# A change to a kernel

A Trainium2 kernel in raw Bass. Each change is traced through the code before it is run; then its result is given, and at the end why.

## The inputs

From the reference program:

~~~python
D_MODEL = 2048
BATCH = 1
SEQ = 256
DEPTH = 1
DEC_BATCH = 8
DEC_SEQ = 1
PAST_LEN = 2048
PAGE_SIZE = 128
N_META = 16
N_HEADS = 8
DK = D_MODEL // 16
DV = D_MODEL // N_HEADS
D_CONV = D_MODEL
CONV_W = 3
D_FF = 11 * D_MODEL // 4
CHUNK = 128
EPS = 1e-6
D_IN_PROJ = 4 * D_CONV + 2 * N_HEADS * DK + 3 * N_HEADS * DV + 2 * N_HEADS
kernel_name = 'hybrid_shortconv_mlstm_decoder_step'
_drawn_inputs = setup_inputs
def setup_inputs(seed: int = 0) -> dict:
    key = jax.random.key(seed)
    ks = jax.random.split(key, 20)
    def nrm(k, shape, scale):
        return jax.random.normal(k, shape, jnp.float32) * scale
    return {
        'x_prompt': nrm(ks[0], (BATCH, SEQ, D_MODEL), 1.0),
        'x_sample': nrm(ks[1], (DEC_BATCH, DEC_SEQ, D_MODEL), 1.0),
        'state_mlstm_C': nrm(ks[2], (DEPTH, DEC_BATCH, N_HEADS, DK, DV), DK ** -0.5),
        'state_mlstm_n': nrm(ks[3], (DEPTH, DEC_BATCH, N_HEADS, DK), DK ** -0.5),
        'state_mlstm_m': nrm(ks[4], (DEPTH, DEC_BATCH, N_HEADS), 1.0),
        'state_shortconv': nrm(ks[5], (DEPTH, DEC_BATCH, CONV_W - 1, D_CONV), 0.5),
        'state_ffnconv': nrm(ks[6], (DEPTH, DEC_BATCH, CONV_W - 1, 2 * D_FF), 0.5),
        'meta_tokens': nrm(ks[7], (N_META, D_MODEL), 1.0),
        'norm1_g': 1.0 + nrm(ks[8], (DEPTH, D_MODEL), 0.02),
        'w_in': nrm(ks[9], (DEPTH, D_MODEL, D_IN_PROJ), D_MODEL ** -0.5),
        'b_if': jnp.concatenate([nrm(ks[10], (DEPTH, N_HEADS), 0.1),
                                 3.0 + nrm(ks[11], (DEPTH, N_HEADS), 0.5)], axis=-1),
        'w_shortconv': nrm(ks[12], (DEPTH, CONV_W, D_CONV), CONV_W ** -0.5),
        'w_out': nrm(ks[13], (DEPTH, D_MODEL, D_MODEL), D_MODEL ** -0.5),
        'norm2_g': 1.0 + nrm(ks[14], (DEPTH, D_MODEL), 0.02),
        'w_up': nrm(ks[15], (DEPTH, D_MODEL, 2 * D_FF), D_MODEL ** -0.5),
        'w_ffconv': nrm(ks[16], (DEPTH, CONV_W, 2 * D_FF), CONV_W ** -0.5),
        'w_down': nrm(ks[17], (DEPTH, D_FF, D_MODEL), D_FF ** -0.5),
        'norm_f_g': 1.0 + nrm(ks[18], (D_MODEL,), 0.02),
    }
def setup_inputs(seed=0):
    import zlib
    import numpy as np
    out = dict(_drawn_inputs(seed))
    spreads = {}
    factors = {'norm2_g': 2.904, 'norm_f_g': 2.826}
    for name, (base, spread) in spreads.items():
        noise = np.random.default_rng([zlib.crc32(name.encode()), seed]).standard_normal(out[name].shape)
        drawn = base * np.exp(spread * noise) if base else spread * noise
        out[name] = __import__('jax').numpy.asarray(drawn.astype(out[name].dtype))
    for name, factor in factors.items():
        out[name] = (out[name] * factor).astype(out[name].dtype)
    return out
~~~

## The kernel

This version passes the check below. Parts that the changes do not touch are left out, as marked.

~~~python
import numpy as np
import concourse.bass as bass
from concourse import mybir
from contextlib import ExitStack
def hybrid_decoder_step(nc, ins, outs, scratch_rows, scratch_v, scratch_q):
    f32, f32r = mybir.dt.float32, mybir.dt.float32r
    ALU, ACT = mybir.AluOpType, mybir.ActivationFunctionType
    (x_prompt, x_sample, state_C, state_n, state_m, state_sconv, state_fconv, meta, norm1_g,
     w_in, b_if, w_sconv, w_out, norm2_g, w_up, w_fconv, w_down, norm_f_g) = ins
    (y_prompt, y_sample, p_C, p_n, p_m, p_sconv, p_fconv,
     s_C, s_n, s_m, s_sconv, s_fconv) = outs
    P = 128
    D = w_in.shape[1]
    NMETA = meta.shape[0]
    SEQ = x_prompt.shape[1]
    NS = x_sample.shape[0]
    H = state_C.shape[2]
# ... lines 18 to 22 left out
    FT = DFF // P
    TP = NMETA + SEQ
    NT = TP + NS
# ... lines 26 to 28 left out
    NCU = NT - C0
    NM = NT - M0
    PM = TP - M0
    NF = NT - NMETA
    T2 = TP - 2 * P
    TL = NT - 2 * P
# ... lines 35 to 44 left out
    JG = DK // GS
    QC = DV + 8
    WARM = 5
    PB = 6 * KT + CW * 2 * FT + 8
# ... lines 49 to 55 stand in the diff
    HEAD_U = 32
    U_B = H * HEAD_U
    U_C = U_B + 2 * KT
    U_CH = 4 * FC + 3 * KT
    S_B = U_B // 2
# ... lines 61 to 67 stand in the diff
    WG = W2 + T2
    WN = WG + 3
    GF = 32
    GR = GF + H
    ctx = ExitStack()
    with ctx:
        def sb(name, shape, dt=f32):
            return ctx.enter_context(nc.sbuf_tensor(name, shape, dt))
        def sem(name):
            return ctx.enter_context(nc.semaphore(name))
        xres = sb("xres", [P, KT, NT])
        xh = sb("xh", [P, KT, NT], f32r)
        xl = sb("xl", [P, KT, NT], f32r)
# ... lines 81 to 84 left out
        ones = sb("ones", [P, P])
        vecs = sb("vecs", [P, 6 * KT + CW * 2 * FT])
        rbc = sb("rbc", [P, NT])
        pre_s = sb("pre_s", [P, KT, NS])
        pre_f = sb("pre_f", [P, 2 * FT, NS])
        n_new = sb("n_new", [P, NS, H])
# ... lines 91 to 94 left out
        scn = sb("scn", [P, 2 * P + NS * H])
# ... lines 96 to 98 left out
        m_last = sb("m_last", [H, NS + 1])
# ... lines 100 to 103 left out
        cursor = [0]
        def at(name, shape, dt=f32):
            size = int(np.prod(shape[1:])) * 4
            size = (size + 31) // 32 * 32
            t = nc.alloc_sbuf_tensor_at(name, shape, dt, offset=base + cursor[0])
            cursor[0] += size
            assert cursor[0] <= REGION, (name, cursor[0])
            return t
# ... lines 112 to 114 left out
        sample_0 = cursor[0]
# ... lines 116 to 119 left out
        qkd = at("qkd", [P, NS, 3])
        kv = at("kv", [P, 2, DV])
        assert cursor[0] <= sample_0 + NS * DV * 4
        cursor[0] = sample_0 + NS * DV * 4
        q_t = at("q_t", [P, NM])
        k_t = at("k_t", [P, NT])
# ... lines 126 to 132 stand in the diff
        rb = at("rb", [P, RW])
        den = at("den", [P, NM])
        rden = at("rden", [P, NM])
        h_t = at("h_t", [P, 2, NM])
# ... lines 137 to 147 left out
        so = at("so", [P, NM])
        sbm = at("sbm", [P, NM])
        a_gated = at("a_gated", [P, NM])
# ... lines 151 to 157 stand in the diff
        var_rows = at("var_rows", [6 * KT, P])
        wf_rows = at("wf_rows", [2 * FT, CW, P])
        sc_rows = at("sc_rows", [P, 2, P])
# ... lines 161 to 170 left out
        assert cursor[0] <= 2 * KT * NM * 4
        cursor[0] = 2 * KT * NM * 4
# ... lines 173 to 176 left out
        gex = at("gex", [GR, NT])
        assert cursor[0] <= 2 * KT * NM * 4 + 2 * NS * DV * 4
        cursor[0] = 2 * KT * NM * 4 + 2 * NS * DV * 4 + 22 * 1024
        sq_junk = at("sq_junk", [P, D])
        cursor[0] = 2 * KT * NM * 4 + 2 * NS * DV * 4 + 30 * 1024
        diag = at("diag", [P, 3, P])
        gz = at("gz", [GR, NT])
        gabs = at("gabs", [GR, NT])
        lf = at("lf", [H, NT])
        ig = gz[0:H, :]
        bcum = at("bcum", [H, TP])
        a_row = at("a_row", [H, TP])
        a_max = at("a_max", [H, TP])
        m_row = at("m_row", [H, TP])
        pre_exp = at("pre_exp", [H, PM + 3 * NS])
        rows = at("rows", [H, RW])
        mp = at("mp", [H, NS])
        lf_m = at("lf_m", [H, NS])
        ones_row = at("ones_row", [H, TP])
        cursor[0] = 2 * KT * NM * 4
# ... lines 197 to 214 left out
        cursor[0] = 0
        hl = at("hl", [P, FC, NF], f32r)
        cursor[0] = hh_b
        hh = at("hh", [P, FC, NF], f32r)
        yt = at("yt", [P, 2, D])
        cursor[0] = FC * NF * 4
        ys = at("ys", [NS, D])
        cursor[0] = cursor_co
        uo = at("uo", [2 * FT, NLAST, P])
        bank = [ctx.enter_context(nc.psum_tensor(f"strip{i}", [P, 512], f32)) for i in range(RING)]
        aux = [ctx.enter_context(nc.psum_tensor(f"aux{i}", [P, 512], f32)) for i in range(4)]
        unit_landed = [sem(f"unit_landed{i}") for i in range(RING)]
        hi_done = sem("hi_done")
        lo_done = sem("lo_done")
        unit_used = sem("unit_used")
        evacuated = sem("evacuated")
        norm_in, params_in, states_in, gates_in = sem("norm_in"), sem("params_in"), sem("states_in"), sem("gates_in")
        x_in = [sem(f"x_in{q}") for q in range(4)]
        ends_in = sem("ends_in")
        first_lo, mp_done, bias_done = sem("first_lo"), sem("mp_done"), sem("bias_done")
        fconv_in = sem("fconv_in")
        const_done = sem("const_done")
        norm_turned, params_turned, copied = sem("norm_turned"), sem("params_turned"), sem("copied")
        x_turned, x_copied, x_kept, xh_done, xl_done = (
            sem("x_turned"), sem("x_copied"), sem("x_kept"), sem("xh_done"), sem("xl_done"))
        gw_split, gz_done, scale_done, msq_clear, bias_in = (
            sem("gw_split"), sem("gz_done"), sem("scale_done"), sem("msq_clear"), sem("bias_in"))
        ssq_done, ms_done, rms_done, rtok_done, diag_done = (
            sem("ssq_done"), sem("ms_done"), sem("rms_done"), sem("rtok_done"), sem("diag_done"))
        r_spread, r_done = sem("r_spread"), sem("r_done")
        f_turned, g_step, g_act = sem("f_turned"), sem("g_step"), sem("g_act")
        s_step, a_turned, a3_done = sem("s_step"), sem("a_turned"), sem("a3_done")
        rows_done, rows_stored, rb_in = sem("rows_done"), sem("rows_stored"), sem("rb_in")
        pre_step = sem("pre_step")
        c_in, c_stored, vs_stored, vb_in, pc_stored = (
            sem("c_in"), sem("c_stored"), sem("vs_stored"), sem("vb_in"), sem("pc_stored"))
        arg_done, exp_done, masked, g3_done, p_done = (
# ... lines 252 to 259 stand in the diff
        dec_done, kv_ready, c_updated, sacc_step = sem("dec_done"), sem("kv_ready"), sem("c_updated"), sem("sacc_step")
        cu_done, conv_step, a_done, ag_done, p_gate, b_done, mixed, mix_split = (
            sem("cu_done"), sem("conv_step"), sem("a_done"), sem("ag_done"), sem("p_gate"),
            sem("b_done"), sem("mixed"), sem("mix_split"))
        sig_a, sig_o, sig_b = sem("sig_a"), sem("sig_o"), sem("sig_b")
        sq_done, acc_done, x2g_step, acc_clear = (
            sem("sq_done"), sem("acc_done"), sem("x2g_step"), sem("acc_clear"))
        last_turned, last_copied, r2_spread, r2_step, r2_root = (
            sem("last_turned"), sem("last_copied"), sem("r2_spread"), sem("r2_step"), sem("r2_root"))
        fconv_step, sig_f, gg_done, hid_done, hid_split = (
            sem("fconv_step"), sem("sig_f"), sem("gg_done"), sem("hid_done"), sem("hid_split"))
        x3_step, y_turned, y_copied, ssqf_done, rf_step, rf_root, y_done, y1_done = (
            sem("x3_step"), sem("y_turned"), sem("y_copied"), sem("ssqf_done"), sem("rf_step"),
            sem("rf_root"), sem("y_done"), sem("y1_done"))
        up_turned, up_copied = sem("up_turned"), sem("up_copied")
        last_stored, moved, stored = sem("last_stored"), sem("moved"), sem("stored")
# ... lines 276 to 281 left out
        def col(c, j):
            return vecs[:, bass.ds(c * KT + j, 1)]
# ... lines 284 to 352 left out
        def _(g):
# ... lines 354 to 383 left out
            for c in (0, 1):
                o = c * GF
                g.tensor_tensor(gwl[:, :, o:o + H], gw[:, :, c * H:(c + 1) * H], gwh[:, :, o:o + H].bitcast(f32),
                                ALU.subtract).then_inc(gw_split, 1)
# ... lines 388 to 396 left out
            g.memset(pt[:, :], 0.0).then_inc(const_done, 1)
            g.memset(v_tok[:, 0:2, :], 1.0).then_inc(const_done, 1)
            g.memset(v_tok[:, 2, :], 0.0).then_inc(const_done, 1)
            g.memset(kg[:, :, :], 0.0).then_inc(const_done, 1)
            g.wait_ge(const_done, 13)
            g.memset(v_tok[0:T2, 2, DV:DV + 1], 1.0).then_inc(const_done, 1)
            for c0, q0, s0, nr, nq in ((0, M0, 0, P, PM), (W1, P, P, P, PM - Q1), (W2, 2 * P, 2 * P, T2, T2)):
                g.affine_select(out=mask[0:nr, c0:c0 + nq], in_=mask[0:nr, c0:c0 + nq], compare_op=ALU.is_ge,
                                fill=0.0, base=q0 - s0, pattern=[[1, nq]], channel_multiplier=-1)\
                 .then_inc(const_done, 1)
            scv = scn[:, 0:2 * P].rearrange("p (b t j) -> p t j b", b=NS, t=CW - 1)
            g.wait_ge(copied, 3)
            def spread(lo, n):
                return vecs[:, lo:lo + n].unsqueeze(2).broadcast_to([P, n, NS])
# ... lines 411 to 414 left out
            g.tensor_tensor(pre_s[:, :, :], pre_s[:, :, :], ts, ALU.add).then_inc(pre_step, 1)
            def conv_state():
                g.wait_ge(copied, 6)
                fcv = fct[:, :, :, :].rearrange("p b t f -> p t f b")
                g.tensor_tensor(pre_f[:, :, :], fcv[:, 0], spread(6 * KT, 2 * FT), ALU.mult).then_inc(pre_step, 1)
                g.wait_ge(pre_step, 3)
                g.tensor_tensor(tmp_f[:, :, :], fcv[:, 1], spread(6 * KT + 2 * FT, 2 * FT), ALU.mult)\
                 .then_inc(pre_step, 1)
                g.wait_ge(pre_step, 5)
                g.tensor_tensor(pre_f[:, :, :], pre_f[:, :, :], tmp_f[:, :, :], ALU.add).then_inc(pre_step, 1)
            dec = rb[:, R_DEC:R_DEC + NS]
# ... lines 426 to 431 stand in the diff
                g.wait_ge(evacuated, out_of(s0 + 1))
# ... lines 433 to 449 stand in the diff
                        g.tensor_tensor(c_st[:, :, :], c_st[:, :, :], dec_p, ALU.mult)\
                         .then_inc(dec_done, 1)
                        g.wait_ge(dec_done, n + 1)
                        for jp in range(JG // 2):
# ... lines 454 to 456 left out
                            g.tensor_tensor(kv[:, :, :], vg[:, :].unsqueeze(1).broadcast_to([P, 2, DV]),
                                            kw_p.unsqueeze(2).broadcast_to([P, 2, DV]), ALU.mult).then_inc(kv_ready, 1)
                            g.wait_ge(kv_ready, n * (JG // 2) + (jp + 1))
                            g.tensor_tensor(c_st[:, 2 * jp:2 * jp + 2, :], c_st[:, 2 * jp:2 * jp + 2, :], kv[:, :, :],
                                            ALU.add).then_inc(c_updated, 1)
# ... lines 462 to 466 left out
                    g.tensor_tensor(a_gated[:, :], a_gated[:, :], sa[:, :], ALU.mult).then_inc(ag_done, 1)
                    g.wait_ge(sig_o, j + 1)
                    g.wait_ge(sig_b, j + 1)
# ... lines 470 to 476 stand in the diff
                    g.tensor_tensor(mx[:, :], a_gated[:, :], so[:, :], ALU.add).then_inc(mixed, 1)
            back(0, first=True)
            with g.Fori(1, H) as n:
                back(n)
            g.sem_inc(acc_done, 1)
            with g.Fori(0, KT) as m:
                g.wait_ge(sq_done, m + 2)
                g.wait_ge(acc_done, m + 1)
                g.tensor_tensor(acc[:, :], acc[:, :], sqs[:, :], ALU.add).then_inc(acc_done, 1)
# ... lines 486 to 495 left out
            with g.Fori(KT, 2 * KT) as m:
                g.wait_ge(sq_done, m + 2)
                g.wait_ge(acc_done, m + 1)
                g.tensor_tensor(acc[:, 0:NF], acc[:, 0:NF], sqs[:, 0:NF], ALU.add).then_inc(acc_done, 1)
        @block.scalar
        def _(act):
# ... lines 502 to 522 left out
            for k in range(KT):
# ... lines 524 to 526 left out
                if k % 2 == 1:
                    act.activation(xres[:, k, :], x_bank[k % 4][:, 0:NT], ACT.Copy).then_inc(x_copied, 1)
# ... lines 529 to 557 left out
            def front(n, first=False):
                for i in range(8):
# ... lines 560 to 573 left out
                    if first and i == 6:
                        act.wait_ge(s_step, 12)
                        act.activation(rows[:, R_EM:RW], pre_exp[:, :], ACT.Exp).then_inc(rows_done, 1)
# ... lines 577 to 589 left out
            def back(n, first=False, last=False):
                j0 = n * 2
                s0 = n * 16
                for i in range(8, HEAD_U):
# ... lines 594 to 597 left out
                    if i == 9:
                        act.wait_ge(arg_done, n + 1)
                        act.activation(wx[:, :], arg[:, :], ACT.Exp).then_inc(exp_done, 1)
# ... lines 601 to 610 left out
                        act.dma_start(scratch_v[bass.ds(n, 1), :].rearrange("a (b v) -> (a b) v", b=NS), v24[T2:T2 + NS, :])\
                           .then_inc(vs_stored, 16)
                    if i == 11:
                        act.wait_ge(qkd_turned, n + 1)
# ... lines 615 to 636 left out
                            act.wait_ge(evacuated, out_of(s0 + 9 + 6 * jj))
                            act.activation(sbm[:, :], gb[:, :], ACT.Sigmoid).then_inc(sig_b, 1)
                    if i == 22:
                        act.wait_ge(c_updated, n * (JG // 2) + JG // 2)
# ... lines 641 to 648 stand in the diff
            back(0, first=True)
            front(1)
            with act.Fori(1, H - 1) as n:
# ... lines 652 to 739 left out
        def _(v):
# ... lines 741 to 762 left out
            v.tensor_reduce(sel[:, :], ident[:, :].rearrange("p (g b) -> p b g", b=NS), mybir.AxisListType.X, ALU.add)\
             .then_inc(sel_done, 1)
            for k in range(KT):
                v.wait_ge(xh_done, k + 1)
                if k % 2 == 0:
                    v.tensor_copy(xres[:, k, :], x_bank[k % 4][:, 0:NT]).then_inc(x_kept, 1)
# ... lines 769 to 781 left out
            v.tensor_scalar(msq[:, 0:2], ssq[:, 0:2], 1.0 / D, EPS, ALU.mult, ALU.add).then_inc(ms_done, 1)
            v.tensor_scalar(msq[0:TL, 2:3], ssq[0:TL, 2:3], 1.0 / D, EPS, ALU.mult, ALU.add).then_inc(ms_done, 1)
# ... lines 784 to 790 left out
            def front(n, first=False):
                u0 = n * HEAD_U
                s0 = n * 16
                for i in range(8):
                    step(n, HEAD_U, 0, i)
                    if first and i == 3:
                        v.wait_ge(r_spread, 1)
                        v.tensor_copy(rbc[:, :], aux[3][:, 0:NT]).then_inc(r_done, 1)
                        v.wait_ge(r_done, 1)
                        v.wait_ge(gz_done, 1)
                        v.tensor_tensor(gz[:, :], aux[1][0:GR, 0:NT], rbc[0:GR, :], ALU.mult).then_inc(g_step, 1)
                        v.wait_ge(bias_done, 1)
                        v.wait_ge(g_step, 1)
                        v.tensor_scalar(gz[:, :], gz[:, :], b_col[:, :], None, ALU.add).then_inc(g_step, 1)
# ... lines 805 to 807 left out
                        take(u0 + 1, 0, q_t[:, :], M0, NM)
                    if first and i == 4:
                        v.wait_ge(g_act, 1)
                        v.tensor_scalar(gex[GF:GR, :], gex[GF:GR, :], 1.0, None, ALU.add).then_inc(g_step, 1)
                        v.wait_ge(g_act, 2)
                        v.scalar_tensor_tensor(out=lf[:, :], in0=gz[GF:GR, :], scalar=0.0, in1=gabs[GF:GR, :],
                                               op0=ALU.min, op1=ALU.subtract).then_inc(s_step, 1)
                        v.wait_ge(s_step, 1)
                        v.tensor_tensor_scan(bcum[:, :], ones_row[:, :], lf[:, 0:TP], 0.0, ALU.mult, ALU.add)\
                         .then_inc(s_step, 1)
                        v.wait_ge(s_step, 2)
                        v.tensor_tensor(a_row[:, :], ig[:, 0:TP], bcum[:, :], ALU.subtract).then_inc(s_step, 1)
# ... lines 820 to 823 left out
                        v.tensor_tensor(lf_m[:, :], lf[:, TP:NT], mp[:, :], ALU.add).then_inc(s_step, 1)
                        v.wait_ge(s_step, 5)
                        v.tensor_scalar(rows[:, 0:PM], a_max[:, M0:TP], -1.0, None, ALU.mult).then_inc(s_step, 1)
                        v.tensor_tensor(m_row[:, :], bcum[:, :], a_max[:, :], ALU.add).then_inc(s_step, 1)
# ... lines 828 to 838 stand in the diff
                        take(u0 + 1, 0, q_t[:, :], M0, NM)
                    if i == 3:
                        take(u0 + 3, 1, k_t[:, :], 0, NT)
                    if i == 5:
                        take(u0 + 5, 2, v_t[:, 0, :], 0, NT)
                    if first and i == 7:
                        v.wait_ge(a_turned, 1)
                        v.tensor_copy(a3[:, 0:2, :], aux[1][:, 0:2 * H].rearrange("p (j h) -> p j h", j=2))\
                         .then_inc(a3_done, 1)
                        v.tensor_copy(a3[0:T2, 2, :], aux[1][0:T2, 2 * H:3 * H]).then_inc(a3_done, 1)
# ... lines 849 to 855 stand in the diff
                hs = n * HST
                last = {9: (us, C0, NCU), 11: (cgs, C0, NCU), 13: (bs, M0, NM), 15: (ga, M0, NM), 17: (go, M0, NM),
                        19: (gb, M0, NM)}
                for i in range(8, HEAD_U):
                    k = 8 + (i - 8) % 12
                    if k in last:
                        out, c0, width = last[k]
                        take(u0 + i, i // 2 % RING, out[:, :], c0, width)
                    step(n, HEAD_U, 0, i)
                    if i == 8:
                        v.wait_ge(rb_in, n * 16 + 16)
                        for j, (c0, q0, nr, nq) in enumerate(((0, 0, P, PM), (W1, Q1, P, PM - Q1), (W2, Q2, T2, T2))):
                            v.tensor_scalar(arg[0:nr, c0:c0 + nq], rb[0:nr, q0:q0 + nq],
                                            a3[0:nr, j, bass.ds(n, 1)], 0.0, ALU.add, ALU.min)
                        v.tensor_scalar(arg[:, WG:WN], a3[:, :, bass.ds(n, 1)].rearrange("p j a -> p (j a)"),
                                        rb[:, PM - 1:PM], 0.0, ALU.add, ALU.min).then_inc(arg_done, 1)
                    if i == 10:
                        v.wait_ge(scores_done, n + 1)
                        v.wait_ge(masked, n + 1)
                        v.scalar_tensor_tensor(out=pt[:, 0:W2], in0=aux[0][:, 0:W2], scalar=KSCALE, in1=wx[:, 0:W2],
                                               op0=ALU.mult, op1=ALU.mult)
                        v.scalar_tensor_tensor(out=pt[0:T2, W2:WG], in0=aux[0][0:T2, W2:WG], scalar=KSCALE,
# ... lines 878 to 907 stand in the diff
                        v.wait_ge(c_updated, n * (JG // 2) + (jp + 1))
                        for a in range(2):
                            jg = 2 * jp + a
# ... lines 911 to 913 left out
                            else:
                                v.wait_ge(sacc_step, sa0 + (jg - 1))
                                v.scalar_tensor_tensor(out=sacc[:, a, :], in0=c_st[:, jg, :],
                                                       scalar=qkd_g[:, jg:jg + 1], in1=sacc[:, a, :],
                                                       op0=ALU.mult, op1=ALU.add).then_inc(sacc_step, 1)
                        if i == 19:
                            v.wait_ge(sacc_step, sa0 + JG)
                            v.tensor_tensor(sacc[:, 0, :], sacc[:, 0, :], sacc[:, 1, :], ALU.add).then_inc(sacc_step, 1)
                    if i == 18:
                        v.wait_ge(pc_done, n + 1)
# ... lines 924 to 940 stand in the diff
                        j = n * 2 + jj
                        k = i - 12 * jj
                        if k == 12:
                            v.wait_ge(cu_done, j + 1)
                            v.tensor_scalar(cu_last[:, :, bass.ds(j, 1)].rearrange("p t a -> p (t a)"), cu[:, NCU - NLAST:NCU],
# ... lines 946 to 948 left out
                            v.scalar_tensor_tensor(out=cv[:, 0:PM], in0=cu[:, 1:1 + PM], scalar=col(4, j), in1=cv[:, 0:PM],
                                                   op0=ALU.mult, op1=ALU.add).then_inc(conv_step, 1)
                            v.wait_ge(pre_step, 3)
                            v.tensor_tensor(cv[:, PM:NM], cv[:, PM:NM], pre_s[:, bass.ds(j, 1), :].rearrange("p a b -> p (a b)"),
                                            ALU.add).then_inc(conv_step, 1)
                            v.wait_ge(conv_step, j * 5 + 3)
                            v.scalar_tensor_tensor(out=cv[:, 0:PM], in0=cu[:, 0:PM], scalar=col(3, j), in1=cv[:, 0:PM],
                                                   op0=ALU.mult, op1=ALU.add).then_inc(conv_step, 1)
                        if (k == 24 and jj == 0) or (k == 19 and jj == 1):
                            v.wait_ge(mixed, j + 1)
                            v.tensor_scalar(mh[:, bass.ds(j, 1), :].rearrange("p a t -> p (a t)"), mx[:, :], 1.0, None,
                                            ALU.mult).then_inc(mix_split, 1)
                            v.wait_ge(mix_split, j * 2 + 1)
                            v.tensor_tensor(ml[:, bass.ds(j, 1), :].rearrange("p a t -> p (a t)"), mx[:, :],
                                            mh[:, bass.ds(j, 1), :].rearrange("p a t -> p (a t)").bitcast(f32),
                                            ALU.subtract).then_inc(mix_split, 1)
            front(0, first=True)
# ... lines 966 to 969 left out
            def tile_of(t, m, a, b):
                return t[:, bass.ds(m, 1), a:b].rearrange("p a t -> p (a t)")
# ... lines 972 to 974 left out
            with v.Fori(0, KT // 4) as n:
                for q in range(4):
# ... lines 977 to 987 left out
                    v.scalar_tensor_tensor(out=tile_of(xl, m, 0, NM), in0=x2s[:, :], scalar=col(1, m),
                                           in1=tile_of(xh, m, 0, NM).bitcast(f32), op0=ALU.mult,
                                           op1=ALU.subtract).then_inc(x2g_step, 1)
                    step(n, 8, U_B, 2 * q + 1)
            v.wait_ge(r2_spread, 1)
            v.tensor_scalar(rm2[:, :], aux[0][:, 0:NM], 1.0 / D, EPS, ALU.mult, ALU.add).then_inc(r2_step, 1)
# ... lines 994 to 1077 left out
        def _(pe):
# ... lines 1079 to 1087 left out
            def turn_x(lo, hi):
                for k in range(lo, hi):
# ... lines 1090 to 1093 left out
                    for j in range(3):
                        r = P if j < 2 else TL
                        mm = turn(x_bank[k % 4][:, j * P:j * P + r], x_tok[0:r, j, k * P:(k + 1) * P], r)
                    mm.then_inc(x_turned, 1)
            def first_hi(s, lo, hi):
                c0 = M0 if s == 0 else 0
# ... lines 1100 to 1107 left out
            def first_lo_part(s, h):
                c0 = M0 if s == 0 else 0
# ... lines 1110 to 1113 left out
                for k in range(KU):
                    mm = pe.matmul(bank[s][:, 0:NT - c0], w_lo[:, 2 * s + h, k * P:(k + 1) * P], xh[:, h * KU + k, c0:NT],
                                   start=False, stop=(h == 1 and k == KU - 1))
                return mm
            def gates(lo, hi):
                for k in range(lo, hi):
                    for t, (wt, xt) in enumerate(((gwh, xh), (gwh, xl), (gwl, xh))):
                        mm = pe.matmul(aux[1][0:GR, 0:NT], wt[:, k, :], xt[:, k, :], start=(k == 0 and t == 0),
# ... lines 1122 to 1153 left out
            def unit(u, slot, b, k0, kk, rh, rl, c0, c1, first, last, waits=()):
# ... lines 1155 to 1164 left out
                for k in range(kk):
                    w = slice(k * P, (k + 1) * P)
                    mm = pe.matmul(bank[b][:, 0:c1 - c0], w_lo[:, slot, w], rh[:, k0 + k, c0:c1],
                                   start=False, stop=(last and k == kk - 1))
                mm.then_inc(unit_used, 1)
            def strip(s, u, i, b, rh, rl, c0, c1, need=(), between=None):
                for h in range(2):
# ... lines 1172 to 1176 left out
                    unit(u + h, (i + h) % RING, b, h * KU, KU, rh, rl, c0, c1, h == 0, h == 1, waits)
# ... lines 1178 to 1182 left out
            def spread_r():
                pe.wait_ge(diag_done, 3)
                for j in range(3):
                    r = P if j < 2 else TL
                    mm = pe.matmul(aux[3][:, j * P:j * P + r], ones[0:r, :], diag[0:r, j, 0:r], start=True, stop=True)
                mm.then_inc(r_spread, 1)
            def front(n, first=False):
                for s in range(4):
# ... lines 1191 to 1193 left out
                    if first and s == 2:
# ... lines 1195 to 1197 left out
                        for t in range(8):
                            mm = turn(aux[2 + t // 4][:, (t % 4) * P:(t % 4 + 1) * P], fc_rows[:, t, :], P)
                            if t % 4 == 3:
                                mm.then_inc(f_turned, 1)
                        for t in range(3):
                            mm = turn(aux[0][:, t * P:(t + 1) * P], fc_rows[:, 8 + t, :], P)
                        mm.then_inc(f_turned, 1)
                    if first and s == 3:
                        pe.wait_ge(r_done, 1)
                        pe.wait_ge(s_step, 3)
                        for j in range(3):
                            r = P if j < 2 else T2
                            mm = turn(aux[1][0:r, j * H:(j + 1) * H], a_row[:, j * P:j * P + r], H)
                        mm.then_inc(a_turned, 1)
            def back(n):
                for s in range(4, 16):
                    wide = (s - 4) % 6 < 2
                    mix_strip(n, s, C0 if wide else M0, NT)
                    if s == 4:
                        pe.wait_ge(evacuated, out_of(n * 16 + 3))
                        for c0, k0, nr, q0, nq in ((0, 0, P, 0, PM), (W1, P, P, Q1, PM - Q1), (W2, 2 * P, T2, Q2, T2)):
                            mm = pe.matmul(aux[0][0:nr, c0:c0 + nq], k_t[:, k0:k0 + nr], q_t[:, q0:q0 + nq],
                                           start=True, stop=True)
                        mm.then_inc(scores_done, 1)
# ... lines 1222 to 1225 left out
                        for w in range(2):
                            turn(aux[2][0:T2 + NS, (2 + w) * P:(3 + w) * P], v_t[:, w, 2 * P:NT], P)
                        turn(aux[3][0:T2, 0:P], k_t[:, 2 * P:TP], P).then_inc(kv_turned, 1)
                    if s == 5:
                        pe.wait_ge(kv_done, n + 1)
                        pe.wait_ge(qkd_done, n * 3 + 3)
                        turn(aux[3][0:3 * NS, QC:QC + P], qkd[:, :, :].rearrange("p b t -> p (b t)"), P)\
                            .then_inc(qkd_turned, 1)
# ... lines 1234 to 1250 stand in the diff
                            mm = pe.matmul(aux[0][:, PM + w * NS:PM + (w + 1) * NS], sacc[:, 0, w * P:(w + 1) * P],
                                           sel[:, :], start=True, stop=True)
                        mm.then_inc(sample_done, 1)
            front(0, first=True)
# ... lines 1255 to 1262 left out
            out_strip(0, 0, tiles_ready(mix_split, 2, 0, KT))
            for q in range(1, 4):
                out_strip(0, q)
# ... lines 1266 to 1272 stand in the diff
            turn(aux[0][0:NS + 1, 3 * P:3 * P + H], m_last[:, :], H)
            turn(aux[3][0:H, 3 * P:4 * P], pn_new[:, :], P).then_inc(last_turned, 1)
            def up_strip(c, i, q, need=(), between=None):
# ... lines 1276 to 1283 left out
            for c in range(CH):
                if c == 0:
                    def spread_r2():
                        pe.wait_ge(last_copied, 1)
                        pe.wait_ge(acc_done, KT + 1)
                        pe.matmul(aux[0][:, 0:NM], ones[:, :], acc[:, :], start=True, stop=True).then_inc(r2_spread, 1)
# ... lines 1290 to 1312 left out
            for m in range(KT):
                free = (evacuated, s1 + m + 2) if m < RING - 1 else (x3_step, 2 * (m + 1 - RING) + 1)
                down_strip(1, m // 4, m % 4, hid_need if m == 0 else (), free)
                if m == 0:
                    pe.wait_ge(last_copied, 2)
                    for t in range(NLAST):
                        mm = turn(aux[t // 4][0:2 * FT, (t % 4) * P:(t % 4 + 1) * P], up_last[:, t, :], P)
                        if t % 4 == 3 or t == NLAST - 1:
                            mm.then_inc(up_turned, 1)
# ... lines 1322 to 1325 left out
            for j in range(3):
                r = P if j < 2 else NS
                mm = pe.matmul(aux[3][0:r, j:j + 1], acc[:, j * P:j * P + r], ones[:, 0:1], start=True, stop=True)
            mm.then_inc(ssqf_done, 1)
# ... lines 1330 to 1356 left out
~~~

## The check

Each version is built for the chip and then run in the instruction-level simulator with its race detector on. The run must end, and the outputs must be finite and agree with the reference within bounds. A version can fail by a data race, a semaphore race, a deadlock, NaN or inf, wrong values, a read of memory that it has not written, or a refusal by the build. The simulator fills memory that was never written with NaN and refuses most reads of bytes that still belong to an earlier tile.

## Change 1, to the kernel above

~~~diff
--- before.py
+++ after.py
@@ -49,7 +49,7 @@
     KU = 8
     RING = 4
     HST = 5
-    HSS = 4
+    PST = 6
     CH = 2
     FC = FT // CH
     DOWN_UNITS = ((0, 8), (8, 8), (16, FC - 16))
@@ -61,7 +61,7 @@
     S_C = S_B + KT
     S_CH = 2 * FC + KT
     U_END = U_C + CH * U_CH
-    R_EM, R_DEC, R_W, R_ES, RW = PM, 2 * PM, 2 * PM + NS, 2 * PM + 2 * NS, 2 * PM + 3 * NS
+    R_EM, R_ES, R_DEC, R_W, RW = PM, 2 * PM, 2 * PM + NS, 2 * PM + 2 * NS, 2 * PM + 3 * NS
     Q1, Q2 = P - M0, 2 * P - M0
     W1 = PM
     W2 = W1 + PM - Q1
@@ -126,7 +126,13 @@
         v_t = at("v_t", [P, 2, NT])
         v_tok = at("v_tok", [P, 3, DV + 1])
         kg = at("kg", [P, 3, DK])
+        arg_0 = cursor[0]
+        p_hi = at("p_hi", [P, NM], f32r)
+        cursor[0] = arg_0
         arg = at("arg", [P, WN])
+        wx_0 = cursor[0]
+        p_lo = at("p_lo", [P, NM], f32r)
+        cursor[0] = wx_0
         wx = at("wx", [P, WN])
         mask = at("mask", [P, WN])
         pt = at("pt", [P, WG])
@@ -151,7 +157,6 @@
         mx = at("mx", [P, NM])
         g3 = at("g3", [P, 3])
         wsc = at("wsc", [P, NS])
-        qp = at("qp", [P, NS])
         sn = at("sn", [P, NS])
         cursor[0] = 0
         x_tok = at("x_tok", [P, 3, D])
@@ -252,8 +257,9 @@
             sem("arg_done"), sem("exp_done"), sem("masked"), sem("g3_done"), sem("p_done"))
         scores_done, kv_turned, kv_done, vs_done = (
             sem("scores_done"), sem("kv_turned"), sem("kv_done"), sem("vs_done"))
-        wsc_done, qkd_done, qkd_turned, qn_done, sn_done, sel_done = (
-            sem("wsc_done"), sem("qkd_done"), sem("qkd_turned"), sem("qn_done"), sem("sn_done"), sem("sel_done"))
+        wsc_done, qkd_done, qkd_turned, sn_done, sel_done = (
+            sem("wsc_done"), sem("qkd_done"), sem("qkd_turned"), sem("sn_done"), sem("sel_done"))
+        psum_step, n_kept = sem("psum_step"), sem("n_kept")
         sample_done, num_done, cn_done, pc_done = (
             sem("sample_done"), sem("num_done"), sem("cn_done"), sem("pc_done"))
         h_step, hs_step, n_step = sem("h_step"), sem("hs_step"), sem("n_step")
@@ -426,6 +432,8 @@
             def back(n, first=False):
                 s0 = n * 16
                 j0 = n * 2
+                if first:
+                    conv_state()
                 g.wait_ge(rb_in, n * 16 + 16)
                 g.tensor_tensor(wsc[:, :], rb[:, R_W:R_W + NS], scale_t[:, :], ALU.mult).then_inc(wsc_done, 1)
                 g.tensor_tensor(qkd[:, :, 2], dec, ones[:, 0:NS], ALU.mult).then_inc(qkd_done, 1)
@@ -433,17 +441,34 @@
                 g.tensor_tensor(qkd[:, :, 0], q_t[:, PM:NM], ones[:, 0:NS], ALU.mult).then_inc(qkd_done, 1)
                 g.wait_ge(wsc_done, n + 1)
                 g.tensor_tensor(qkd[:, :, 1], k_t[:, TP:NT], wsc[:, :], ALU.mult).then_inc(qkd_done, 1)
+                g.tensor_tensor(sn[:, :], scn[:, 2 * P:].rearrange("p (b h) -> p b h", b=NS)[:, :, bass.ds(n, 1)]
+                                .rearrange("p b a -> p (b a)"), dec, ALU.mult).then_inc(sn_done, 1)
+                g.wait_ge(qkd_done, n * 3 + 3)
+                g.wait_ge(sn_done, n * 2 + 1)
+                g.tensor_tensor(sn[:, :], sn[:, :], qkd[:, :, 1], ALU.add).then_inc(sn_done, 1)
+                g.wait_ge(sn_done, n * 2 + 2)
+                g.tensor_tensor(n_new[:, :, bass.ds(n, 1)].rearrange("p b a -> p (b a)"), sn[:, :], ones[:, 0:NS],
+                                ALU.mult).then_inc(n_kept, 1)
                 g.wait_ge(exp_done, n + 1)
                 g.tensor_tensor(g3[:, :], wx[:, WG:WN], scale_t[:, 0:3], ALU.mult).then_inc(g3_done, 1)
                 g.tensor_tensor(wx[:, 0:WG], wx[:, 0:WG], mask[:, 0:WG], ALU.mult).then_inc(masked, 1)
-                if first:
-                    conv_state()
                 for jj in range(2):
                     j = j0 + jj
                     s = s0 + 4 + 6 * jj
                     g.wait_ge(evacuated, out_of(s + 1))
                     g.tensor_tensor(cu[:, :], us[:, :], cgs[:, :], ALU.mult).then_inc(cu_done, 1)
                     if jj == 0:
+                        ps = n * PST
+                        g.wait_ge(p_done, n + 1)
+                        g.tensor_tensor(wx[:, Q1:PM], pt[:, Q1:PM], pt[:, W1:W2], ALU.add).then_inc(psum_step, 1)
+                        g.tensor_tensor(wx[:, 0:Q1], pt[:, 0:Q1], ones[:, 0:Q1], ALU.mult).then_inc(psum_step, 1)
+                        g.tensor_tensor(wx[:, PM:NM], q_t[:, PM:NM], sn[:, :], ALU.mult).then_inc(psum_step, 1)
+                        g.wait_ge(psum_step, ps + 1)
+                        g.tensor_tensor(wx[:, Q2:PM], wx[:, Q2:PM], pt[:, W2:WG], ALU.add).then_inc(psum_step, 1)
+                        g.wait_ge(psum_step, ps + 4)
+                        g.tensor_tensor(p_hi[:, :], wx[:, 0:NM], ones[:, 0:1].broadcast_to([P, NM]), ALU.mult).then_inc(psum_step, 1)
+                        g.wait_ge(psum_step, ps + 5)
+                        g.tensor_tensor(p_lo[:, :], wx[:, 0:NM], p_hi[:, :].bitcast(f32), ALU.subtract).then_inc(psum_step, 1)
                         g.wait_ge(vb_in, n * 32 + 32)
                         g.wait_ge(c_in, n * 16 + 16)
                         dec_p = qkd_g[:, 2 * JG:2 * JG + 1].unsqueeze(2).broadcast_to([P, JG, DV])
@@ -470,7 +495,7 @@
                     g.tensor_tensor(so[:, :], so[:, :], sbm[:, :], ALU.mult).then_inc(p_gate, 1)
                     g.wait_ge(p_gate, j + 1)
                     g.wait_ge(h_step, n * HST + HST)
-                    g.wait_ge(hs_step, n * HSS + HSS)
+                    g.wait_ge(hs_step, n + 1)
                     g.tensor_tensor(so[:, :], so[:, :], h_t[:, jj, :], ALU.mult).then_inc(b_done, 1)
                     g.wait_ge(ag_done, j + 1)
                     g.wait_ge(b_done, j + 1)
@@ -641,8 +666,8 @@
                         act.dma_start(s_C_v[n], c_st[:, :, :].rearrange("p j v -> p (j v)")).then_inc(c_stored, 16)
                     if i == 28 and not last:
                         act.wait_ge(h_step, n * HST + HST)
-                        act.wait_ge(hs_step, n * HSS + HSS)
-                        act.wait_ge(n_step, n * 2 + 2)
+                        act.wait_ge(hs_step, n + 1)
+                        act.wait_ge(n_kept, n + 1)
                         act.dma_start(rb[:, :], scratch_rows[bass.ds(n + 1, 1), :].broadcast_to([P, RW]))\
                          .then_inc(rb_in, 16)
             front(0, first=True)
@@ -828,11 +853,11 @@
                         v.tensor_tensor(m_last[:, 0:NS], lf_m[:, :], ig[:, TP:NT], ALU.max).then_inc(s_step, 1)
                         v.wait_ge(s_step, 8)
                         v.tensor_scalar(pre_exp[:, 0:PM], m_row[:, M0:TP], -1.0, None, ALU.mult).then_inc(s_step, 1)
-                        v.tensor_tensor(pre_exp[:, PM:PM + NS], lf_m[:, :], m_last[:, 0:NS], ALU.subtract)\
+                        v.tensor_tensor(pre_exp[:, PM + NS:PM + 2 * NS], lf_m[:, :], m_last[:, 0:NS], ALU.subtract)\
                          .then_inc(s_step, 1)
-                        v.tensor_tensor(pre_exp[:, PM + NS:PM + 2 * NS], ig[:, TP:NT], m_last[:, 0:NS], ALU.subtract)\
+                        v.tensor_tensor(pre_exp[:, PM + 2 * NS:PM + 3 * NS], ig[:, TP:NT], m_last[:, 0:NS], ALU.subtract)\
                          .then_inc(s_step, 1)
-                        v.tensor_scalar(pre_exp[:, PM + 2 * NS:PM + 3 * NS], m_last[:, 0:NS], -1.0, None, ALU.mult)\
+                        v.tensor_scalar(pre_exp[:, PM:PM + NS], m_last[:, 0:NS], -1.0, None, ALU.mult)\
                          .then_inc(s_step, 1)
                         v.tensor_scalar(m_last[:, NS:NS + 1], m_row[:, TP - 1:TP], 1.0, None, ALU.mult).then_inc(s_step, 1)
                     if i == 1 and not first:
@@ -849,7 +874,6 @@
                         v.wait_ge(a3_done, 2)
                     if i == 7:
                         take(u0 + 7, 3, v_t[:, 1, :], 0, NT)
-            dec = rb[:, R_DEC:R_DEC + NS]
             def back(n):
                 u0 = n * HEAD_U
                 s0 = n * 16
@@ -878,30 +902,20 @@
                                                in1=wx[0:T2, W2:WG], op0=ALU.mult, op1=ALU.mult).then_inc(p_done, 1)
                     if i == 14:
                         v.wait_ge(num_done, n + 1)
-                        v.tensor_tensor(den[:, 0:PM], aux[2][:, 0:PM], rb[:, R_EM:R_EM + PM], ALU.max)\
+                        v.tensor_tensor(den[:, :], aux[2][:, 0:NM], rb[:, R_EM:R_EM + NM], ALU.max)\
                          .then_inc(h_step, 1)
                         v.wait_ge(h_step, hs + 1)
-                        v.scalar_tensor_tensor(out=den[:, 0:PM], in0=aux[2][:, 0:PM], scalar=-1.0, in1=den[:, 0:PM],
+                        v.scalar_tensor_tensor(out=den[:, :], in0=aux[2][:, 0:NM], scalar=-1.0, in1=den[:, :],
                                                op0=ALU.mult, op1=ALU.max)\
                                                 .then_inc(h_step, 1)
                         v.wait_ge(h_step, hs + 2)
-                        v.reciprocal(rden[:, 0:PM], den[:, 0:PM])\
+                        v.reciprocal(rden[:, :], den[:, :])\
                          .then_inc(h_step, 1)
                         v.wait_ge(h_step, hs + 3)
                         v.tensor_tensor(h_t[:, 0, 0:PM], aux[0][:, 0:PM], rden[:, 0:PM], ALU.mult)\
                          .then_inc(h_step, 1)
                         v.tensor_tensor(h_t[:, 1, 0:PM], aux[1][:, 0:PM], rden[:, 0:PM], ALU.mult)\
                          .then_inc(h_step, 1)
-                    if i == 13:
-                        v.tensor_tensor(sn[:, :], scn[:, 2 * P:].rearrange("p (b h) -> p b h", b=NS)[:, :, bass.ds(n, 1)]
-                                        .rearrange("p b a -> p (b a)"), dec, ALU.mult).then_inc(sn_done, 1)
-                        v.wait_ge(qkd_done, n * 3 + 3)
-                        v.wait_ge(sn_done, n * 2 + 1)
-                        v.tensor_tensor(sn[:, :], sn[:, :], qkd[:, :, 1], ALU.add).then_inc(sn_done, 1)
-                        v.wait_ge(sn_done, n * 2 + 2)
-                        v.tensor_tensor(qp[:, :], q_t[:, PM:NM], sn[:, :], ALU.mult).then_inc(qn_done, 1)
-                        v.tensor_scalar(n_new[:, :, bass.ds(n, 1)].rearrange("p b a -> p (b a)"), sn[:, :], 1.0, None,
-                                        ALU.mult).then_inc(n_step, 1)
                     if 16 <= i < 20:
                         jp = i - 16
                         sa0 = n * (JG + 1)
@@ -924,17 +938,8 @@
                         v.tensor_scalar(pn_new[:, bass.ds(n, 1)], pc[:, DV:DV + 1], 1.0, None, ALU.mult)\
                          .then_inc(n_step, 1)
                     if i == 22:
-                        ss = n * HSS
-                        s_num, s_den = aux[0][:, PM:PM + 2 * NS], aux[0][:, PM + 2 * NS:PM + 3 * NS]
                         v.wait_ge(sample_done, n + 1)
-                        v.tensor_tensor(den[:, PM:NM], s_den, rb[:, R_ES:R_ES + NS], ALU.max).then_inc(hs_step, 1)
-                        v.wait_ge(hs_step, ss + 1)
-                        v.scalar_tensor_tensor(out=den[:, PM:NM], in0=s_den, scalar=-1.0, in1=den[:, PM:NM],
-                                               op0=ALU.mult, op1=ALU.max).then_inc(hs_step, 1)
-                        v.wait_ge(hs_step, ss + 2)
-                        v.reciprocal(rden[:, PM:NM], den[:, PM:NM]).then_inc(hs_step, 1)
-                        v.wait_ge(hs_step, ss + 3)
-                        v.tensor_tensor(h_t[:, :, PM:NM], s_num.rearrange("p (a b) -> p a b", a=2),
+                        v.tensor_tensor(h_t[:, :, PM:NM], aux[0][:, PM:PM + 2 * NS].rearrange("p (a b) -> p a b", a=2),
                                         rden[:, PM:NM].unsqueeze(1).broadcast_to([P, 2, NS]), ALU.mult)\
                          .then_inc(hs_step, 1)
                     for jj in range(2):
@@ -1234,17 +1239,18 @@
                     if s == 6:
                         pe.wait_ge(p_done, n + 1)
                         pe.wait_ge(vs_done, n * 2 + 2)
-                        for a in range(3):
+                        for a in range(2):
                             for t, (c0, q0) in enumerate(((0, 0), (W1, Q1), (W2, Q2))):
-                                lhs = ones[:, :] if a == 2 else v_tok[:, t, a * P:(a + 1) * P]
-                                mm = pe.matmul(aux[a][:, q0:PM], lhs, pt[:, c0:c0 + PM - q0], start=(t == 0), stop=(t == 2))
-                        mm.then_inc(num_done, 1)
+                                pe.matmul(aux[a][:, q0:PM], v_tok[:, t, a * P:(a + 1) * P], pt[:, c0:c0 + PM - q0],
+                                          start=(t == 0), stop=(t == 2))
                         for t in range(3):
                             mm = pe.matmul(aux[3][:, 0:DV + 1], kg[:, t, :], v_tok[:, t, :], start=(t == 0), stop=(t == 2))
                         mm.then_inc(cn_done, 1)
+                        pe.wait_ge(psum_step, n * PST + PST)
+                        pe.matmul(aux[2][:, 0:NM], ones[:, :].bitcast(f32r), p_hi[:, :], start=True, stop=False)
+                        pe.matmul(aux[2][:, 0:NM], ones[:, :].bitcast(f32r), p_lo[:, :], start=False, stop=True)\
+                          .then_inc(num_done, 1)
                     if s == 10:
-                        pe.wait_ge(qn_done, n + 1)
-                        pe.matmul(aux[0][:, PM + 2 * NS:PM + 3 * NS], ones[:, :], qp[:, :], start=True, stop=True)
                         pe.wait_ge(sel_done, 1)
                         pe.wait_ge(sacc_step, (n + 1) * (JG + 1))
                         for w in range(2):
@@ -1266,7 +1272,8 @@
             with pe.Fori(1, KT // 4) as i:
                 for q in range(4):
                     out_strip(i, q)
-            pe.wait_ge(n_step, 2 * H)
+            pe.wait_ge(n_step, H)
+            pe.wait_ge(n_kept, H)
             for t in range(NLAST):
                 turn(aux[1 + t // 4][0:KT, (t % 4) * P:(t % 4 + 1) * P], cu_last[:, t, :], P)
             turn(aux[3][0:NS * H, 2 * P:3 * P], n_new[:, :, :].rearrange("p b h -> p (b h)"), P)
~~~

### Trace

1. Hunks in order.
- `HSS` goes, `PST = 6` comes.
- `rb`/`rows` columns are reordered to EM, ES, DEC, W.
- New `f32r` tensors: `p_hi` on the bytes of `arg`, `p_lo` on the bytes of `wx`. `qp` is removed.
- `qn_done` is removed; `psum_step` and `n_kept` are added.
- GpSimd `back`: `conv_state()` moves to the top, `sn` and `n_new` move in from VectorE, and six `psum_step` instructions touch `wx`, `pt`, `p_hi`, `p_lo`. The `hs_step` wait becomes `n + 1`.
- ScalarE `i == 28` waits `hs_step >= n + 1` and `n_kept >= n + 1`.
- VectorE: `pre_exp` is reordered, `den`/`rden` widen to `NM`, the `i == 13` block goes, `i == 22` keeps one instruction.
- TensorE: `aux[2]` comes from two `f32r` matmuls behind `psum_step`; the `qp` matmul goes; the tail waits `n_step >= H` and `n_kept >= H`.

2. Sizes. TP = 272, NT = 280, T2 = 16, NS = 8, H = 8. The line that sets `M0` is left out. The passing matmul reads `pt[:, W2 : W2 + PM - Q2]`, and PM − Q2 = 272 − 256 = 16 = T2. Likewise PM − Q1 = 144 = W2 − W1, so the adds `wx[:, Q1:PM]` with `pt[:, W1:W2]` and `wx[:, Q2:PM]` with `pt[:, W2:WG]` match in width. WN = PM + 163 exceeds NM = PM + 8, so both aliases fit inside their hosts. The cursor advances by the size of `arg` and `wx` as before.

3. Row layout. `rows[:, R_EM:RW] = exp(pre_exp)`. The new `pre_exp` order is −m_row (PM columns), −m_last (ES), lf_m − m_last (DEC), ig − m_last (W). That is the order of `R_EM, R_ES, R_DEC, R_W`. So `rb[:, R_EM:R_EM + NM]` is EM followed by ES, the floor wanted for prompt and sample columns. The number of `s_step` increments is unchanged, so `act.wait_ge(s_step, 12)` still covers the four `pre_exp` writes.

4. Counts.
- `hs_step`: one increment per head; waits `n + 1` are 1 at n = 0 and 8 at n = 7.
- `n_step`: the printed `pn_new` increment remains, 8 in total, which meets `H`.
- `n_kept`: one per head, total 8.
- `sn_done`: two per head; waits 1, 2 at n = 0 and 15, 16 at n = 7, each the full count so far.

5. Are the `psum_step` waits exact? Call the six instructions A to F. At n = 0, A, B and C increment, then `wait_ge(psum_step, ps + 1)` precedes D. D reads `wx[:, Q2:PM]`, written by A alone; B writes `0:Q1` and C writes `PM:NM`. Could B or C supply the first increment? The Trainium skill ("GPSIMD Engine Reference") states that each core runs its queue in strict order and that an instruction completes only when all eight cores are done. Every core finishes its share of A before B, and all three are same-partition operations, so value 1 implies A. Value ps + 4 is the full count of A to D, ps + 5 adds E, and TensorE's `n * 6 + 6` is 6 at n = 0 and 48 at n = 7. A detector that did not credit queue order would flag ps + 1; this is the thinnest wait, but `wait_ge(s_step, 5)` style waits are not needed to close it, the stated core order does.

6. Overwrite of `wx` by A to C. VectorE reads `wx[:, 0:WG]` at `i == 10`; `p_done` rides on the second of its two instructions, and VectorE's queue is strict FIFO. `g.wait_ge(p_done, n + 1)` precedes A. GpSimd's own `masked` write of `wx` is waited on by VectorE before that. `g3` reads `wx[:, WG:WN]`, outside `0:NM`. Rows T2 to 127 of `pt[:, W2:WG]` hold the zero from `g.memset(pt...)`, so D adds finite data.

7. Alias `p_hi` over `arg`. The last reader of `arg` is the `Exp`, and GpSimd waits `exp_done >= n + 1` earlier in `back`. At head n + 1, VectorE writes `arg` at `i == 8`, after its `i == 14` wait on `num_done >= n + 1`, which rides on the matmul after the `p_hi` one; matmuls complete in program order. All of `arg` that `Exp` reads is either rewritten under `arg` or lies in columns from W2 up, beyond NM, which `p_hi` never writes.

8. Alias `p_lo` over `wx`. F reads `wx[:, 0:NM]` and writes the same bytes element for element. Nothing reads `wx[:, 0:NM]` again until the next `Exp` rewrites all of `wx`. That `Exp` waits `arg_done >= n + 2`, raised after `num_done >= n + 1`. The chain orders it behind the `p_lo` matmul.

9. `sn`. Inputs: `dec` behind `rb_in`, `scn` behind the earlier `copied >= 3`, `qkd[:, :, 1]` behind `qkd_done >= 3n + 3`. C reads `sn` after `sn_done >= 2n + 2` and `q_t` after the `evacuated` wait. At head n + 1 `sn` is rewritten: C of head n is covered by the wait ps + 4. The `n_new` read has no direct wait on GpSimd, but the write follows `rb_in`, whose DMA follows `n_kept >= n + 1` on ScalarE. That same wait protects GpSimd's reads of `rb` against the reload.

10. Removed waits. The `i == 13` block held `qkd_done`, needed only for `sn`; later readers of `qkd_g` depend on left-out lines. TensorE's `qn_done` guarded `qp` only. At `s == 10` the sample matmuls into `aux[0]` wait `sacc_step`, raised at `i == 19`, after VectorE's `i == 14` reads. `rden[:, PM:NM]` is written at `i == 14` and covered by `h_step >= hs + 3` before `i == 22`.

11. PSUM. `aux[2]` holds transposed `k` and the transposed last block of `v` before the new group. TensorE waits `vs_done` at `s == 6` and `kv_done` at `s == 5`; the readers themselves are left out. `start=True` clears the bank's `has_written` bits, not its data; both matmuls write columns `0:NM`, at most 280 of 512. `num_done` still follows the `aux[0]`, `aux[1]` groups.

12. Deadlock? TensorE at `s == 6` waits GpSimd, which needs `evacuated` for strip s0 + 5, `p_done`, `exp_done`. All hang on TensorE work issued before this wait, and VectorE's takes at `i == 9, 11` precede its `num_done` wait. `conv_state()` needs `copied >= 6`, whose producers are left out; the printed `f_turned` transposes are in `front(0)`, and nothing printed makes them wait on `back`.

13. Operand legality. `p_hi` and `p_lo` are `f32r` tensors written with `f32r` output by GpSimd, SBUF only. The stationary operand is different: `ones = sb("ones", [P, P])` is declared `f32`, and the new matmuls read `ones[:, :].bitcast(f32r)`. Other `f32r` matmul operands here (`xh`, `xl`, `hl`, `p_hi`) are declared `f32r` and produced by a converting instruction; bitcasts elsewhere run only `f32r` to `f32`. The Trainium skill ("DMA: Bandwidth & Descriptors") notes that writing float32r counts as a cast, so it is a distinct format. No instruction writes `ones` under `f32r`: its bytes reach the array through a producer with `f32` output. Whether the build accepts this the Trainium skill does not say. The value 1.0 is exact, so the risk is refusal, not accuracy.

14. Values. ones · (hi + lo) sums over partitions the three `pt` blocks and q·n, the old denominators to near fp32.

15. Weighing. Layout, counts, aliases and PSUM order close on printed lines. Two points stay live: the `f32`-produced `ones` consumed as `f32r`, met at build on every schedule if rejected, and the ps + 1 wait, met later. The first is not settled by any printed rule, and the second closes on core order. The forecast is a pass, with the riskiest data access, F's in-place write of `p_lo` over `wx`, closed by `wait_ge(psum_step, ps + 5)` and the `num_done` to `arg_done` chain.

Verdict before the run: it passes the check (chance of passing: 57 in 100).

### Result

The version passed the check. It also gave the right result on a Trainium2 chip.

## Why change 1 passed

A near version was refused by the build:

~~~text
AssertionError: SBUF tensor arg_64 offset=192952 not aligned to 32
  line 1359, in kernel: hybrid_decoder_step(nc, ins, outs, rows, vrows, qrows)
  line 131, in hybrid_decoder_step: arg = at("arg", [P, WN])
  line 108, in at: t = nc.alloc_sbuf_tensor_at(name, shape, dt, offset=base + cursor[0])
~~~

From that version to this one:

~~~diff
--- before.py
+++ after.py
@@ -127,9 +127,11 @@
         v_tok = at("v_tok", [P, 3, DV + 1])
         kg = at("kg", [P, 3, DK])
+        arg_0 = cursor[0]
         p_hi = at("p_hi", [P, NM], f32r)
-        cursor[0] -= NM * 4
+        cursor[0] = arg_0
         arg = at("arg", [P, WN])
+        wx_0 = cursor[0]
         p_lo = at("p_lo", [P, NM], f32r)
-        cursor[0] -= NM * 4
+        cursor[0] = wx_0
         wx = at("wx", [P, WN])
         mask = at("mask", [P, WN])
@@ -460,10 +462,10 @@
                         g.wait_ge(p_done, n + 1)
                         g.tensor_tensor(wx[:, Q1:PM], pt[:, Q1:PM], pt[:, W1:W2], ALU.add).then_inc(psum_step, 1)
-                        g.tensor_scalar(wx[:, 0:Q1], pt[:, 0:Q1], 1.0, None, ALU.mult).then_inc(psum_step, 1)
+                        g.tensor_tensor(wx[:, 0:Q1], pt[:, 0:Q1], ones[:, 0:Q1], ALU.mult).then_inc(psum_step, 1)
                         g.tensor_tensor(wx[:, PM:NM], q_t[:, PM:NM], sn[:, :], ALU.mult).then_inc(psum_step, 1)
                         g.wait_ge(psum_step, ps + 1)
                         g.tensor_tensor(wx[:, Q2:PM], wx[:, Q2:PM], pt[:, W2:WG], ALU.add).then_inc(psum_step, 1)
                         g.wait_ge(psum_step, ps + 4)
-                        g.tensor_scalar(p_hi[:, :], wx[:, 0:NM], 1.0, None, ALU.mult).then_inc(psum_step, 1)
+                        g.tensor_tensor(p_hi[:, :], wx[:, 0:NM], ones[:, 0:1].broadcast_to([P, NM]), ALU.mult).then_inc(psum_step, 1)
                         g.wait_ge(psum_step, ps + 5)
                         g.tensor_tensor(p_lo[:, :], wx[:, 0:NM], p_hi[:, :].bitcast(f32), ALU.subtract).then_inc(psum_step, 1)
~~~

The weakest place was the new aliasing of `p_hi` on `arg` and `p_lo` on `wx`. The helper `at` advances the cursor by a padded size, `(size + 31) // 32 * 32`, while the allocator demands a 32-byte aligned offset; that rule comes from the message, "not aligned to 32".

The near version stepped back with `cursor[0] -= NM * 4`, the unpadded size. When `NM * 4` is not a multiple of 32, the cursor lands past the start of `p_hi` by the padding. The message shows this: 192952 = 32 × 6029 + 24. If the start of `p_hi` was aligned, the padding is 24 bytes and `NM * 4` is 8 modulo 32 (`M0` is not printed). The build stopped at `arg = at("arg", [P, WN])`, the first allocation after the subtraction.

This version saves `arg_0` and `wx_0` before each alias and restores them with `cursor[0] = arg_0` and `cursor[0] = wx_0`. Host and alias share one aligned start, and since WN = PM + 163 exceeds NM = PM + 8, the later tensors advance as before. The second subtraction, before `wx`, would likely fail the same way (not run).

In time, reuse of those bytes is ordered by `exp_done`, `psum_step` and the `num_done` to `arg_done` chain.

The trace in hindsight. The forecast was right. Steps 2, 7 and 8 decided it: both aliases fit their hosts and their reuse is ordered. Step 2 noted the cursor advance but never tested the 32-byte alignment of the restored offsets, which is what refused the near version.

One claim is false: step 15 says that counts and PSUM order close on printed lines, but the `n_step` total and the readers of `aux[2]` depend on left-out lines, as step 11 itself says of those readers.

The result settles step 13: the build accepted `ones[:, :].bitcast(f32r)`, and the chip gave the right result. It settles step 5 for the detector: `psum_step >= ps + 1` was not flagged. Steps 4 (`n_step` total), 10 (`qkd_g` readers), 11 (readers of `aux[2]`) and 12 (`copied` producers) rested on left-out lines, as did step 9 (that `copied >= 3` covers the columns of `scn` that `sn` reads) and step 13 (the producer of `ones`).

To carry over. When a tensor is aliased onto another through a cursor allocator that pads sizes, check that the cursor returns to the saved start rather than stepping back by the unpadded size, and that the alias fits inside its host.
